# A change to a kernel

A Trainium2 kernel in Tile. Each change is traced through the code before it is run; then its result is given, and at the end why.

## The inputs

From the reference program:

~~~python
D_MODEL = 1024
BATCH = 1
SEQ = 128
DEPTH = 1
DEC_BATCH = 1
DEC_SEQ = 1024
PAST_LEN = 128
GRID_W = 64
CHUNK = 128
D_G = 1024
G_HEADS = 8
G_DIM = D_G // G_HEADS
D_RNN = 1024
LRU_HEADS = 16
LRU_DIM = D_RNN // LRU_HEADS
CONV_W = 4
CONV_PAD_L = 2
LRU_C = 8.0
D_FF = 4 * D_MODEL
N_MOD = 6
EPS = 1e-6
SPLITS = [D_G, 2 * D_G, 2 * D_G + D_RNN, 2 * D_G + 2 * D_RNN, 2 * D_G + 2 * D_RNN + D_MODEL]
IN_COLS = 2 * D_G + 2 * D_RNN + 2 * D_MODEL
kernel_name = "hybrid_gmlp_rglru_diffusion_step"
_drawn_inputs = setup_inputs
def setup_inputs(seed: int = 0) -> dict:
    key = jax.random.key(seed)
    ks = jax.random.split(key, 32)
    nrm = lambda k, s, sc: jax.random.normal(k, s, jnp.float32) * sc
    p_lam = jax.random.uniform(ks[20], (DEPTH, 2, D_RNN), jnp.float32, 0.9, 0.999)
    return {
        'x_prompt': nrm(ks[0], (BATCH, SEQ, D_MODEL), 1.0),
        'x_sample': nrm(ks[1], (DEC_BATCH, DEC_SEQ, D_MODEL), 1.0),
        'state_lru': nrm(ks[2], (DEC_BATCH, DEPTH, 2, D_RNN), 0.5),
        'c': nrm(ks[3], (DEC_BATCH, D_MODEL), 1.0),
        'c_ctx': nrm(ks[4], (D_MODEL,), 1.0),
        'w_ada': nrm(ks[5], (DEPTH, D_MODEL, N_MOD * D_MODEL), 0.5 * D_MODEL ** -0.5),
        'b_ada': nrm(ks[6], (DEPTH, N_MOD * D_MODEL), 0.01),
        'g_pre_mix': 1.0 + nrm(ks[7], (DEPTH, D_MODEL), 0.05),
        'g_post_mix': 1.0 + nrm(ks[8], (DEPTH, D_MODEL), 0.05),
        'g_pre_mlp': 1.0 + nrm(ks[9], (DEPTH, D_MODEL), 0.05),
        'g_post_mlp': 1.0 + nrm(ks[10], (DEPTH, D_MODEL), 0.05),
        'w_in': nrm(ks[11], (DEPTH, D_MODEL, IN_COLS), D_MODEL ** -0.5),
        'g_sgu': 1.0 + nrm(ks[12], (DEPTH, D_G), 0.05),
        'w_sp': nrm(ks[13], (DEPTH, G_HEADS, CHUNK, CHUNK), CHUNK ** -0.5),
        'b_sp': 1.0 + nrm(ks[14], (DEPTH, G_HEADS, CHUNK), 0.05),
        'conv_w': nrm(ks[15], (DEPTH, CONV_W, D_RNN), CONV_W ** -0.5),
        'conv_b': nrm(ks[16], (DEPTH, D_RNN), 0.01),
        'w_ra': nrm(ks[17], (DEPTH, 2, LRU_HEADS, LRU_DIM, LRU_DIM), LRU_DIM ** -0.5),
        'b_ra': nrm(ks[18], (DEPTH, 2, D_RNN), 0.1),
        'w_ri': nrm(ks[19], (DEPTH, 2, LRU_HEADS, LRU_DIM, LRU_DIM), LRU_DIM ** -0.5),
        'b_ri': nrm(ks[21], (DEPTH, 2, D_RNN), 0.1),
        'lam': jnp.log(p_lam) - jnp.log1p(-p_lam),
        'w_br_g': nrm(ks[22], (DEPTH, D_G, D_MODEL), D_G ** -0.5),
        'w_br_r': nrm(ks[23], (DEPTH, D_RNN, D_MODEL), D_RNN ** -0.5),
        'w_out': nrm(ks[24], (DEPTH, D_MODEL, D_MODEL), D_MODEL ** -0.5),
        'w_ff1': nrm(ks[25], (DEPTH, D_MODEL, D_FF), D_MODEL ** -0.5),
        'w_ff2': nrm(ks[26], (DEPTH, D_FF, D_MODEL), D_FF ** -0.5),
    }
def setup_inputs(seed=0):
    import zlib
    import numpy as np
    out = dict(_drawn_inputs(seed))
    spreads = {}
    factors = {'state_lru': 7.429,
     'g_post_mix': 4.33,
     'g_pre_mlp': 3.628,
     'g_post_mlp': 4.108,
     'g_sgu': 7.947,
     'b_sp': 8.0,
     'b_ra': 2.868}
    for name, (base, spread) in spreads.items():
        noise = np.random.default_rng([zlib.crc32(name.encode()), seed]).standard_normal(out[name].shape)
        drawn = base * np.exp(spread * noise) if base else spread * noise
        out[name] = __import__('jax').numpy.asarray(drawn.astype(out[name].dtype))
    for name, factor in factors.items():
        out[name] = (out[name] * factor).astype(out[name].dtype)
    return out
~~~

## The kernel

This version passes the check below. Parts that the changes do not touch are left out, as marked.

~~~python
from contextlib import ExitStack
import concourse.bass as bass
import concourse.tile as tile
from concourse import mybir
from concourse._compat import with_exitstack
from concourse.bass_isa import ReduceOp
F32 = mybir.dt.float32
F32R = mybir.dt.float32r
AF = mybir.ActivationFunctionType
ALU = mybir.AluOpType
PSUM = bass.MemoryType.PSUM
P = 128
D = 1024
KT = D // P
NS = 1024
NP = 128
NT = NS + NP
NTT = NT // P
CW = 384
NC3 = NT // CW
SLOTS = 48
V_CW, V_CB, V_BG, V_LAM, V_H0 = 0, 32, 40, 72, 88
V_GPM, V_GSG, V_C, V_GPL, V_BADA = 104, 112, 120, 136, 144
NV = 192
@with_exitstack
def tile_layer(ctx: ExitStack, tc: tile.TileContext, x, vec, rows, bsp, w_spT, ident_in, w_ada1, w_ada, w_in, w_gate,
               w_br_g, w_br_r, w_out, w_ff1, w_ff2, y_p, y_s, st_out):
    nc = tc.nc
    pe, act, dve, pool, sp = nc.tensor, nc.scalar, nc.vector, nc.gpsimd, nc.sync
    ctx.enter_context(tc.manual_schedule())
    cp = ctx.enter_context(tc.tile_pool(name="cp", bufs=1))
    up = ctx.enter_context(tc.tile_pool(name="up", bufs=SLOTS))
    cnt = [0]
    def U(name, dt=F32, shape=(P, NT)):
        cnt[0] += 1
        return up.tile(list(shape), dt, tag="u", name=f"{name}_{cnt[0]}")
    def C(name, shape, dt=F32):
        return cp.tile(list(shape), dt, tag=name, name=name)
    def f32(t):
        return t.bitcast(F32)
    def split(src, name, shape=(P, NT), eng=None):
        hi, lo = U(name + "h", F32R, shape), U(name + "l", F32R, shape)
        act.activation(hi, src, AF.Copy)
        (eng or dve).tensor_tensor(lo, src, f32(hi), op=ALU.subtract)
        return hi, lo
    def chunks(ap):
        return ap.rearrange("p (c n) -> p c n", c=NC3)
    d_mr = [tc.dram_tile([P, NT], F32, name=f"d_mr{j}") for j in range(KT)]
    d_yr = [tc.dram_tile([P, NT], F32, name=f"d_yr{j}") for j in range(KT - 1)]
    d_x1 = [tc.dram_tile([P, D], F32, name=f"d_xa{t}") for t in range(NTT)]
    d_mod = [[tc.dram_tile([1, D], F32, name=f"d_mod{m}{v}") for v in range(2)] for m in range(4)]
    V = C("V", [P, NV])
    ident = C("ident", [P, P])
    sp.dma_start(V, vec)
    sp.dma_start(ident, ident_in)
    expo = C("expo", [P, 16])
    pool.memset(expo, -0.5)
    sil = C("sil", [P, KT, 2])
    tmp16 = C("tmp16", [P, KT, 2])
    cv = V[:, V_C:V_C + 16].rearrange("p (v k) -> p k v", v=2)
    act.activation(tmp16, cv, AF.Tanh, scale=0.5)
    dve.scalar_tensor_tensor(sil, tmp16, 1.0, cv, op0=ALU.add, op1=ALU.mult)
    dve.tensor_scalar(sil, sil, 0.5, None, op0=ALU.mult)
    def rsqrt_mean(dst, ss, eps):
        pool.tensor_scalar(ss, ss, 1.0 / D, eps, op0=ALU.mult, op1=ALU.add)
        pool.tensor_tensor(dst, ss, expo[:, :dst.shape[-1]], op=ALU.pow)
    w_in_cols = {"u": 0, "xr": 16, "gr": 24, "ga": 32, "gb": 40}
    stream = []
    for j in range(KT):
        stream += [("xr", j), ("gr", j)]
    stream += [("gb", 0), ("gb", 1), ("gb", 2), ("gb", 3), ("gb", 4)]
    for j in range(KT):
        stream += [("br", j)] + ([("gb", j + 5)] if j + 5 < KT else [])
    stream += [("ga", j) for j in range(KT)]
    stream += [("u", j) for j in range(KT)]
    stream += [("bg", j) for j in range(KT)]
    stream += [("f1", j) for j in range(32)]
    def wsrc(kind, j):
        if kind in w_in_cols:
            return w_in[w_in_cols[kind] + j]
        return {"br": w_br_r, "bg": w_br_g, "f1": w_ff1}[kind][j]
    wraw, wconv, wopen = {}, {}, {}
    wpos = [0]
    def w_load(i):
        if i < len(stream) and i not in wraw:
            t = U("wr", F32, (P, D))
            sp.dma_start(t, wsrc(*stream[i]))
            wraw[i] = t
    def w_hi(i, eng=None):
        if i < len(stream) and i not in wconv:
            w_load(i)
            raw = wraw.pop(i)
            wraw[i] = None
            hi, lo = U("wh", F32R, (P, D)), U("wl", F32R, (P, D))
            if eng is None:
                act.activation(hi, raw, AF.Copy)
            else:
                eng.tensor_copy(hi, raw)
            wconv[i] = (hi, lo)
            wopen[i] = raw
    def w_lo(i, eng=None):
        if i in wopen:
            hi, lo = wconv[i]
            (eng or dve).tensor_tensor(lo, wopen.pop(i), f32(hi), op=ALU.subtract)
    def w_convert(i):
        w_hi(i)
        w_lo(i)
    def w_next(kind, j, ahead=True, load=True):
        i = wpos[0]
        assert stream[i] == (kind, j), (stream[i], kind, j)
        w_convert(i)
        wpos[0] += 1
        if load:
            w_load(i + 1)
            w_load(i + 2)
        if ahead:
            w_convert(i + 1)
        return wconv.pop(i)
    def kmm(ps, W, X, k, passes, cs=range(NC3)):
        for p in passes:
            w, v = ((W[0], 0), (W[0], 1), (W[1], 0))[p]
            for c in cs:
                pe.matmul(ps(c), w[:, k * P:(k + 1) * P], X[k][v](c), start=k == 0 and p == 0, stop=k == KT - 1 and p == 2)
    def colmm(ps, W, X, cs=range(NC3), ks=range(KT), between=None, at=()):
        n = 0
        for k in ks:
            for p in range(3):
                kmm(ps, W, X, k, (p,), cs)
                n += NC3
                if between is not None and n in at:
                    next(between)
    def acc(t):
        return lambda c: t[:, c * CW:(c + 1) * CW]
    A1B1 = C("A1B1", [P, 16, 2])
    B1, A1 = A1B1[:, 0:8, :], A1B1[:, 8:16, :]
    ss0, r0 = C("ss0", [P, 16]), C("r0", [P, 16])
    xT = [U("xT") for k in range(KT)]
    silp = U("silp", F32, (P, KT, P))
    pool.memset(silp, 0.0)
    dve.tensor_copy(silp[:, :, 0:2], sil)
    sils = U("sils", F32R, (P, KT, P))
# ... lines 142 to 145 left out
    for t in range(NTT):
        xt.append(U("x", F32, (P, D)))
        sp.dma_start(xt[t], x[t * P:(t + 1) * P, :])
    def ada1_load(g):
        for k in range(KT):
            wa[g, k] = U("wa", F32, (P, D))
            sp.dma_start(wa[g, k], w_ada1[g, k])
    ada1_load(0)
    def ada1_split(g, k, eng=None):
        return split(wa.pop((g, k)), "wa", (P, D), eng)
    def ada1_whole(k, pm):
        w = wa.pop((0, k))
        for q in range(2):
            pe.matmul(pm[q], silp[:, k, :], w[:, q * 512:(q + 1) * 512], start=k == 0, stop=False)
    def ada1(k, pm, w):
        for q in range(2):
            for i in range(2):
                pe.matmul(pm[q], sils[:, k, :], w[i][:, q * 512:(q + 1) * 512], start=k == 0 and i == 0,
                          stop=k == KT - 1 and i == 1)
    def ada1_rows(pm):
        mrow = U("mrow", F32, (4, 2, 512))
        dve.tensor_copy(mrow[:, 0, :], pm[0][:4, :])
        act.activation(mrow[:, 1, :], pm[1][:4, :], AF.Copy)
        return mrow
    def ada1_cols(g, mrow, pmt):
        for i in range(8):
            pe.transpose(pmt[:, i * 4:i * 4 + 4], mrow[:, i // 4, i % 4 * P:(i % 4 + 1) * P], ident[:4, :4])
        o = A1B1.rearrange("p (m g k) v -> p m g k v", m=2, g=2)[:, :, g]
        pt = pmt[:, :32].rearrange("p (m k w v) -> p m k w v", m=2, k=4, w=2)
        bias = V[:, V_BADA:V_BADA + 16].rearrange("p (m g k) -> p m g k", m=2, g=2)[:, :, g]
        dve.tensor_tensor(o, pt[:, :, :, 0], bias.unsqueeze(3).to_broadcast([P, 2, 4, 2]), op=ALU.add)
        dve.tensor_tensor(o, o, pt[:, :, :, 1], op=ALU.add)
        gain = V[:, V_GPM + g * 4:V_GPM + g * 4 + 4].unsqueeze(2).to_broadcast([P, 4, 2])
        dve.scalar_tensor_tensor(o[:, 1], o[:, 1], 1.0, gain, op0=ALU.add, op1=ALU.mult)
# ... lines 180 to 182 left out
    def small():
        lam = V[:, V_LAM:V_LAM + 16]
        act.activation(e1, lam, AF.Abs)
        act.activation(e1, e1, AF.Exp, scale=-1.0)
        dve.tensor_scalar(s1, e1, 2.0, None, op0=ALU.add)
        dve.reciprocal(s1, s1)
# ... lines 189 to 201 left out
    pq = pqs.enter_context(tc.tile_pool(name="pq", bufs=2, space=PSUM, reuse_waits="tile"))
    def P1(name):
        cnt[0] += 1
        return pq.tile([P, 512], F32, tag="p1", name=f"{name}_{cnt[0]}")
    pm1 = [P1("pm") for q in range(2)]
    def warm_up(n):
        for i in range(n):
            pe.matmul(pm1[0], sils[:, 0, :], sils[:, :4, :].rearrange("p k n -> p (k n)"), start=True, stop=True)
    with tc.tile_pool(name="p0", bufs=2, space=PSUM, reuse_waits="tile") as p0:
# ... lines 211 to 214 left out
        def x_norm(t):
            act.activation(junk[:, :D], xt[t], AF.Square, accum_out=ss0[:, t:t + 1])
            rsqrt_mean(r0[:, t:t + 1], ss0[:, t:t + 1], 1e-6)
        def x_scale(t):
            dve.tensor_scalar(xt[t], xt[t], r0[:, t:t + 1], None, op0=ALU.mult)
        pts = {}
        def x_transpose(c, ks):
            for k in ks:
                pts[c, k] = p0.tile([P, CW], F32, tag="pt", name=f"pt{c}_{k}", bufs=4)
                for t in range(3):
                    pe.transpose(pts[c, k][:, t * P:(t + 1) * P], xt[3 * c + t][:, k * P:(k + 1) * P], ident)
        def x_evict(c, ks):
            for k in ks:
                o, pt = xT[k][:, c * CW:(c + 1) * CW], pts.pop((c, k))
                if k % 3 == 1:
                    act.activation(o, pt, AF.Copy)
                else:
                    dve.tensor_copy(o, pt)
        pm = [p0.tile([P, 512], F32, tag="pm", name=f"pm{q}", bufs=2) for q in range(2)]
# ... lines 234 to 267 left out
        pmt = p0.tile([P, CW], F32, tag="pt", name="pmt", bufs=4)
        ada1_cols(0, mrow, pmt)
        warm_up(9)
    with tc.tile_pool(name="pa", bufs=2, space=PSUM, reuse_waits="tile") as pa:
        bank3 = [0]
        def P3(name):
            cnt[0] += 1
            bank3[0] ^= 1
            return pa.tile([P, NC3, 512], F32, tag=f"p3{bank3[0]}", name=f"{name}_{cnt[0]}", bufs=1)
        def pc(t):
            return lambda c: t[:, c, :CW]
        hT, X = [], []
        def modulate(k):
            h, hi, lo = xT[k], U("hh", F32R), U("hl", F32R)
            for v, s in ((0, slice(0, NS)), (1, slice(NS, NT))):
                A, B = A1[:, k, v:v + 1], B1[:, k, v:v + 1]
                for c in (slice(0, CW), slice(CW, NS)) if (k, v) == (0, 0) else (s,):
                    act.activation(hi[:, c], h[:, c], AF.Identity, scale=A, bias=B)
                dve.tensor_scalar(h[:, s], h[:, s], A, B, op0=ALU.mult, op1=ALU.add)
            dve.tensor_tensor(lo, h, f32(hi), op=ALU.subtract)
            xT[k] = None
            hT.append((hi, lo))
            X.append((acc(hi), acc(lo)))
        W0, W1 = w_next("xr", 0, ahead=False, load=False), w_next("gr", 0, ahead=False, load=False)
        px, pg = P3("xr"), P3("gr")
        def ada1_step(ks):
            for k in ks:
                ada1(k, pm1, ada1_split(1, k, pool if k % 2 else None))
        both = ((px, W0), (pg, W1))
        modulate(0)
        modulate(1)
        def k_both(k):
            for passes in ((0, 2), (1,)):
                for ps, W in both:
                    kmm(pc(ps), W, X, k, passes)
# ... lines 303 to 305 left out
        modulate(2)
        colmm(pc(px), W0, X, ks=(2,))
        ada1_step((4, 5))
        modulate(3)
# ... lines 310 to 315 left out
        modulate(4)
        colmm(pc(px), W0, X, ks=(3,))
        colmm(pc(pg), W1, X, ks=(3,))
        k_both(4)
        del mrow, silp, sils, pm
        for k in range(5, KT):
            modulate(k)
            colmm(pc(px), W0, X, ks=(k,))
            colmm(pc(pg), W1, X, ks=(k,))
        del W0, W1
        w_convert(2)
        def gate_hi(j):
            raw = U("gwr", F32, (P, 512))
            sp.dma_start(raw, w_gate[j])
            w = U("gw", F32R, (P, 1024))
            pool.tensor_copy(w[:, :512], raw)
            return raw, w
        def gate_lo(raw, w):
            dve.tensor_tensor(w[:, 512:], raw, f32(w[:, :512]), op=ALU.subtract)
            return w
        def col_matmul(kind, j, between=None, at=(), ahead=False):
            W = w_next(kind, j, ahead=ahead)
            ps = P3(kind)
            colmm(pc(ps), W, X, between=between, at=at)
            return ps
        def xr_evict(ps):
            xr = U("xr")
            act.activation(chunks(xr), ps[:, :, :CW], AF.Copy)
            return xr
        def conv(j, xr):
            xc = U("xc")
            w = lambda k: V[:, V_CW + k * 8 + j:V_CW + k * 8 + j + 1]
            dve.tensor_scalar(xc, xr, w(2), V[:, V_CB + j:V_CB + j + 1], op0=ALU.mult, op1=ALU.add)
            for s, e in ((0, NS), (NS, NT)):
                for k, d in ((0, -2), (1, -1), (3, 1)):
                    a, b = max(s, s - d), min(e, e - d)
                    dve.scalar_tensor_tensor(xc[:, a:b], xr[:, a + d:b + d], w(k), xc[:, a:b], op0=ALU.mult, op1=ALU.add)
            return xc
        def gates(j, gw, xs):
            th = []
            def steps():
                for d in range(2):
                    th.extend([U("th"), U("th")])
                    for h in range(2):
                        ps = P3("g")
                        bank3[0] ^= 1
                        i = d * 2 + h
                        for w in range(2):
                            for c in range(NC3):
                                pe.matmul(ps[:, c, :CW], gw[:, w * 512 + i * P:w * 512 + (i + 1) * P], acc(xs[h])(c),
                                          start=w == 0, stop=w == 1)
                        col = (d * KT + j) * 2 + h
                        o = slice(h * 64, h * 64 + 64)
                        for g in range(2):
                            q = slice(g * 64, g * 64 + 64)
                            act.activation(chunks(th[2 * d + (g ^ h)][o, :]), ps[q, :, :CW], AF.Tanh, scale=0.5,
                                           bias=hbg[q, col:col + 1])
                        yield
            return th, steps()
        def head_hi(xc, xs, h):
            o = slice(h * 64, h * 64 + 64)
            act.activation(xs[h][o, :], xc[o, :], AF.Copy)
        def head_lo(xc, xs):
            for h in range(2):
                o, r = slice(h * 64, h * 64 + 64), slice(64 - h * 64, 128 - h * 64)
                dve.tensor_tensor(xs[h][r, :], xc[o, :], f32(xs[h][o, :]), op=ALU.subtract)
        def decay_tanh(j, th, d):
            tp = U("tp")
            c = slice(d * 8 + j, d * 8 + j + 1)
            act.activation(tp, th[2 * d], AF.Tanh, scale=sp2[:, c], bias=sp2[:, c])
            return tp
        def decay_exp(j, th, d):
            c = slice(d * 8 + j, d * 8 + j + 1)
            act.activation(th[2 * d], th[2 * d], AF.Exp, scale=sp4n[:, c], bias=sp4n[:, c])
        def decay(th, tps):
            for d in range(2):
                a = th[2 * d]
                dve.scalar_tensor_tensor(a, a, 1.0, tps[d], op0=ALU.add, op1=ALU.mult)
                dve.tensor_scalar(a, a, -1.0, 1.0, op0=ALU.mult, op1=ALU.add)
        def norm_act(tps):
            ms = [U("m") for d in range(2)]
            for d in range(2):
                act.activation(ms[d], tps[d], AF.Sqrt, scale=0.25)
            return ms
        def scan(j, d, xc, th, m):
            a, thi = th[2 * d], th[2 * d + 1]
            dve.scalar_tensor_tensor(m, m, 2.5e-7, xc, op0=ALU.max, op1=ALU.mult)
            dve.scalar_tensor_tensor(m, thi, 1.0, m, op0=ALU.add, op1=ALU.mult)
            dve.scalar_tensor_tensor(m, a, 1.0, m, op0=ALU.add, op1=ALU.mult)
            for s, e in ((0, NS), (NS, NT)):
                init = V[:, V_H0 + d * 8 + j:V_H0 + d * 8 + j + 1] if s == 0 else 0.0
                o, aa, bb = thi[:, s:e], a[:, s:e], m[:, s:e]
                if d:
                    o, aa, bb = o[:, ::-1], aa[:, ::-1], bb[:, ::-1]
                dve.tensor_tensor_scan(o, aa, bb, init, op0=ALU.mult, op1=ALU.add)
            last = NS if d else NT - 1
            pool.tensor_copy(states[:, d * 8 + j:d * 8 + j + 1], thi[:, last:last + 1])
        def finish(j, th, eng):
            h = th[1]
            eng.tensor_tensor(h, h, th[3], op=ALU.add)
            y = U("yr")
            eng.tensor_tensor(y, h, gg.pop(j), op=ALU.mult)
            if j + 1 < KT:
                pool.dma_start(d_yr[j], y)
            else:
                yr[j] = y
        def gelu(ps):
            gg = U("gg")
            act.activation(chunks(gg), ps[:, :, :CW], AF.Gelu_apprx_tanh)
            return gg
        def gb_tanh(ps):
            t = U("tb")
            act.activation(chunks(t), ps[:, :, :CW], AF.Tanh, scale=0.5)
            return t
        yr, yrs = {}, []
        warm = C("warm", [P, 1])
        pool.memset(warm, 0.0)
        gg, xcs, tb = {}, {}, {}
        def yr_load(js):
            for j in js:
                yr[j] = U("yrl")
                sp.dma_start(yr[j], d_yr[j])
        def yr_split(js):
            for j in js:
                yrs.append(split(yr.pop(j), "yr"))
        raw, gw = gate_hi(0)
        w_hi(3)
        w_lo(3)
        small()
        gate_lo(raw, gw)
        xr = xr_evict(px)
        gg[0] = gelu(pg)
        del px, pg
        xc = conv(0, xr)
        xs = [U("xs", F32R), U("xs", F32R)]
        for h in range(2):
            head_hi(xc, xs, h)
        head_lo(xc, xs)
        pgr = prev = steps = late = None
        def inner(steps, j, th, tps, nxt):
            next(steps)
            if nxt:
                head_hi(*nxt, 0)
            yield
            next(steps)
            if nxt:
                head_hi(*nxt, 1)
            yield
            for s in steps:
                yield
        for j in range(KT + 1):
            more = j + 1 < KT
            kx, kg = ((("xr", j + 1), ("gr", j + 1)) if more else (("gb", 2 * (j + 1 - KT)), ("gb", 2 * (j + 1 - KT) + 1)))
            if pgr and j < KT:
                gg[j] = gelu(pgr)
            px = col_matmul(*kx, between=steps, at=(12, 30))
            if prev:
                xcp, thp, tps = prev
                for d in range(2):
                    tps.append(decay_tanh(j - 1, thp, d))
                for d in range(2):
                    decay_exp(j - 1, thp, d)
            if more:
                xr = xr_evict(px)
                xcn = conv(j + 1, xr)
                nxt = xcn, [U("xs", F32R), U("xs", F32R)]
            else:
                tb[kx[1]] = gb_tanh(px)
                nxt = None
            if prev:
                ms, tpp = norm_act(tps), tps
            act.activation(warm, warm, AF.Gelu_apprx_tanh)
            if j < KT:
                th, steps = gates(j, gw, xs)
                steps = inner(steps, j, th, [], nxt)
                del xs
            else:
                steps = None
            del px
            pgr = col_matmul(*kg, between=steps, at=(30, 54))
            i = wpos[0]
            w_hi(i, pool)
            w_lo(i)
            w_hi(i + 1, pool)
            if more:
                raw, gw = gate_hi(j + 1)
            if late:
                finish(*late)
                late = None
            if prev:
                decay(thp, tpp)
                scan(j - 1, 0, xcp, thp, ms[0])
                del tpp
            w_lo(i + 1)
            if more:
                gate_lo(raw, gw)
                del raw
                head_lo(*nxt)
            if prev:
                scan(j - 1, 1, xcp, thp, ms[1])
                late = j - 1, thp, pool if j < KT else dve
                del xcp, thp, ms
            if j == KT - 1:
                yr_load(range(3))
                tb[1] = gb_tanh(pgr)
                yr_split(range(3))
            if j < KT:
                prev = xc, th, []
                del th
            if more:
                xc, xs = nxt
            del nxt
        yr_load(range(3, KT - 1))
        tb[3] = gb_tanh(pgr)
        finish(*late)
        del xc, prev, pgr, xr, gw, xcn, steps, late, tps
        yr_split(range(3, KT - 1))
        tb[4] = gb_tanh(col_matmul("gb", 4))
        yr_split((KT - 1,))
        pst = P1("pst")
        pe.transpose(pst[:16, :P], states, ident)
        sto = C("sto", [16, P])
        act.activation(sto, pst[:16, :P], AF.Copy)
        sp.dma_start(st_out, sto)
        rowt = {}
        def ada_load(m, k):
            raw = U("wa", F32, (P, D))
            sp.dma_start(raw, w_ada[k * P:(k + 1) * P, (2 + m) * D:(3 + m) * D])
            return raw
        ada_ready = {}
        ada_sums, ada_rows = [], []
        def ada_row():
            for m, v, t in ada_rows:
                sp.dma_start(d_mod[m][v], t[0:1, :])
            ada_rows.clear()
            if ada_sums:
                m, v, t = ada_sums.pop(0)
                o = U("adr", F32, (P, D))
                pool.partition_all_reduce(o, t, P, ReduceOp.add)
                ada_rows.append((m, v, o))
        def ada_steps():
            raws = [ada_load(0, k) for k in range(2)]
            yield
            for i in range(16):
                m = i // 4
                if i % 4 == 0:
                    a = [U("ada", F32, (P, D)) for v in range(2)]
                for k, raw in enumerate(raws):
                    for v in range(2):
                        sc = sil[:, i % 4 * 2 + k, v:v + 1]
                        if i % 4 == 0 and k == 0:
                            dve.tensor_scalar(a[v], raw, sc, None, op0=ALU.mult)
                        else:
                            dve.scalar_tensor_tensor(a[v], raw, sc, a[v], op0=ALU.mult, op1=ALU.add)
                raws, raw = None, None
# ... lines 571 to 575 left out
                yield
        ada = ada_steps()
        next(ada)
        wv = {}
        def wv_load(h, k):
            raw = U("wvr", F32, (P, 512))
            sp.dma_start(raw, w_in[48 + h * 4 + k // 2, :, (k % 2) * 512:(k % 2 + 1) * 512])
            w = U("wv", F32R, (P, 1024))
            act.activation(w[:, :512], raw, AF.Copy)
            dve.tensor_tensor(w[:, 512:], raw, f32(w[:, :512]), op=ALU.subtract)
            wv[h, k] = w
        Y = [(acc(h), acc(l)) for h, l in yrs]
        for j in range(KT):
            W = w_next("br", j)
            ps = P3("br")
            colmm(pc(ps), W, Y)
            mr = U("mr")
            dve.scalar_tensor_tensor(chunks(mr), chunks(tb.pop(j)), 1.0, ps[:, :, :CW], op0=ALU.add, op1=ALU.mult)
            sp.dma_start(d_mr[j], mr)
            ada_row()
            next(ada)
            if j + 5 < KT:
                tb[j + 5] = gb_tanh(col_matmul("gb", j + 5, ahead=True))
                ada_row()
                next(ada)
        del Y, yrs, mr
        tha = []
        def ga_matmul(j):
            W = w_next("ga", j)
            ps = P3("ga")
            colmm(pc(ps), W, X)
            t = U("ta")
            act.activation(chunks(t), ps[:, :, :CW], AF.Tanh, scale=0.5)
            tha.append(t)
        ga_matmul(0)
        ada_row()
        next(ada)
        for k in range(4):
            wv_load(0, k)
        ga_matmul(1)
        for k in range(4, KT):
            wv_load(0, k)
        ada_row()
        next(ada)
        vt = []
        ssv, rv = C("ssv", [P, KT, NTT]), C("rv", [P, 16])
        for h in range(2):
            vt += [U("v", F32, (P, NTT, P)) for g in range(4)]
            for t in range(NTT):
                if h == 0 and t < KT:
                    wv_load(1, t)
                ps = P1("pv")
                for k in range(KT):
                    xh, xl = hT[k][0][:, t * P:(t + 1) * P], hT[k][1][:, t * P:(t + 1) * P]
                    pe.matmul(ps, xh, wv[h, k][:, :512], start=k == 0, stop=False)
                    pe.matmul(ps, xh, wv[h, k][:, 512:], start=False, stop=False)
                    pe.matmul(ps, xl, wv[h, k][:, :512], start=False, stop=k == KT - 1)
                for g in range(4):
                    act.activation(vt[h * 4 + g][:, t, :], ps[:, g * P:(g + 1) * P], AF.Gelu_apprx_tanh)
            for g in range(h * 4, h * 4 + 4):
                jk = U("jk", F32, (P, NTT, P))
                act.activation(jk, vt[g], AF.Square)
                dve.reduce_sum(ssv[:, g, :], jk, axis=mybir.AxisListType.X)
        wv.clear()
        ssum = C("ssum", [P, NTT])
        wsp = U("wsp", F32, (P, KT, P))
        sp.dma_start(wsp, w_spT)
        bspt = U("bsp", F32, (P, KT, P))
        sp.dma_start(bspt, bsp.to_broadcast([P, KT * P]).rearrange("p (g q) -> p g q", g=KT))
        for j in range(2, KT):
            ga_matmul(j)
            ada_row()
            next(ada, None)
            if j == 2:
                dve.reduce_sum(ssum, ssv.rearrange("p g t -> p t g"), axis=mybir.AxisListType.X)
                rsqrt_mean(rv[:, :NTT], ssum, 1e-6)
            for g in ((0, 1, 2) if j == 2 else (j,)):
                dve.tensor_tensor(vt[g], vt[g], rv[:, :NTT].unsqueeze(2).to_broadcast([P, NTT, P]), op=ALU.mult)
        yg, ygs = [], []
        def yg_split(gs):
            for g in gs:
                ygs.append(split(yg[g], "yg"))
                yg[g] = None
        for g in range(KT):
            pss = P3("s")
            for n in range(NTT):
                pe.matmul(pss[:, n // 3, (n % 3) * P:(n % 3 + 1) * P], vt[g][:, n, :], wsp[:, g, :], start=True, stop=True)
            vt[g] = None
            s = U("s")
            act.activation(chunks(s), pss[:, :, :CW], AF.Copy, scale=V[:, V_GSG + g:V_GSG + g + 1])
            s3 = s.rearrange("p (n q) -> p n q", n=NTT)
            dve.tensor_tensor(s3, s3, bspt[:, g:g + 1, :].to_broadcast([P, NTT, P]), op=ALU.add)
            W = w_next("u", g)
# ... lines 669 to 672 left out
            gu = U("gu")
            act.activation(chunks(gu), ps[:, :, :CW], AF.Gelu_apprx_tanh)
            dve.tensor_tensor(s, s, gu, op=ALU.mult)
            yg.append(s)
            del s, s3, gu
        del wsp, bspt, X, hT
        yg_split(range(4, KT))
        Y = [(acc(h), acc(l)) for h, l in ygs]
        GRP = ((0, 3), (3, 6), (6, 8))
        def KC(name):
            return [[[U(name + "h", F32R, (P, 3, CW)), U(name + "l", F32R, (P, 3, CW))] for c in range(NC3)] for g in range(3)]
        def kc(T, k, c, w):
            return T[k // 3][c][w][:, k % 3, :]
        wo = {}
        def wo_load(h, k):
            raw = U("wor", F32, (P, 512))
            sp.dma_start(raw, w_out[k * P:(k + 1) * P, h * 512:(h + 1) * 512])
            w = U("wo", F32R, (P, 1024))
            act.activation(w[:, :512], raw, AF.Copy)
            dve.tensor_tensor(w[:, 512:], raw, f32(w[:, :512]), op=ALU.subtract)
            wo[h, k] = w
        mg = [None] * 3
        mrl = {0: None}
        def mr_load(j):
            mrl[j] = U("mrl")
            sp.dma_start(mrl[j], d_mr[j])
        mr_load(0)
        for j in range(KT):
            last = j == KT - 1
            W = w_next("bg", j, ahead=not last, load=not last)
            if j >= KT - 3:
                for k in ((0, 1), (2, 3), (4, 5, 6, 7))[j - KT + 3]:
                    wo_load(0, k)
            if j + 1 < KT:
                mr_load(j + 1)
            ps = P3("bg")
            colmm(pc(ps), W, Y)
            t = tha[j]
            tha[j] = None
            dve.scalar_tensor_tensor(chunks(t), chunks(t), 1.0, ps[:, :, :CW], op0=ALU.add, op1=ALU.mult)
            dve.tensor_tensor(t, t, mrl.pop(j), op=ALU.add)
            if j % 3 == 0:
                mg[j // 3] = [[U("mgh", F32R, (P, 3, CW)), U("mgl", F32R, (P, 3, CW))] for c in range(NC3)]
            for c in range(NC3):
                act.activation(kc(mg, j, c, 0), acc(t)(c), AF.Copy)
                dve.tensor_tensor(kc(mg, j, c, 1), acc(t)(c), f32(kc(mg, j, c, 0)), op=ALU.subtract)
        del Y, ygs, t
    pqs.close()
    with tc.tile_pool(name="pb", bufs=8, space=PSUM, reuse_waits="tile") as pb:
        def P1(name):
            cnt[0] += 1
            return pb.tile([P, 512], F32, tag="p1", name=f"{name}_{cnt[0]}")
# ... lines 725 to 727 left out
        for v in range(2):
            for m in (1, 2):
                sp.dma_start(AB2[:, (m - 1) * 2 + v, :], d_mod[m][v].rearrange("o (k p) -> p (o k)", p=P))
        def grow(m, v):
            t, b, g = (U("grow", F32, (P, D)) for i in range(3))
            i = 0 if m == 0 else 1
            sp.dma_start(t, d_mod[m][v].to_broadcast([P, D]))
            sp.dma_start(b, rows[i:i + 1, :].to_broadcast([P, D]))
            sp.dma_start(g, rows[i + 2:i + 3, :].to_broadcast([P, D]))
            dve.tensor_tensor(t, t, b, op=ALU.add)
            dve.tensor_tensor(t, t, g, op=ALU.mult)
            return t
        sse, rse = C("sse", [P, 2 * NTT, 2]), C("rse", [P, 2 * NTT])
        h2 = [[None] * NC3 for _ in range(3)]
        def x_load(t):
            xx = U("xe", F32, (P, D))
            sp.dma_start(xx, x[t * P:(t + 1) * P, :])
            return xx
        xe = {0: x_load(0), 1: x_load(1)}
        def finish_e(t, xn):
            c, o = t // 3, (t % 3) * P
            v = 1 if t == NTT - 1 else 0
            if t % 3 == 0:
                for g in range(3):
                    h2[g][c] = [U("h2h", F32R, (P, 3, CW)), U("h2l", F32R, (P, 3, CW))]
            hf = U("h2f", F32, (P, KT, P))
            for g, (k0, k1) in enumerate(GRP):
# ... lines 755 to 757 left out
                for k in range(k0, k1):
                    act.activation(hf[:, k, :], ps[:, (k - k0) * P:(k - k0 + 1) * P], AF.Identity,
                                   scale=A2[v][:, k:k + 1], bias=B2[v][:, k:k + 1])
                dst = [h2[g][c][w][:, :k1 - k0, o:o + P] for w in range(2)]
                act.activation(dst[0], hf[:, k0:k1, :], AF.Copy)
                dve.tensor_tensor(dst[1], hf[:, k0:k1, :], f32(dst[0]), op=ALU.subtract)
        PRE = 2
        X2 = [((lambda c, k=k: kc(h2, k, c, 0)), (lambda c, k=k: kc(h2, k, c, 1))) for k in range(KT)]
        def pf(ps):
            return lambda c: ps[c][:, :CW]
        pend = None
        for t in range(NTT):
# ... lines 770 to 784 left out
            for h in range(2):
# ... lines 786 to 791 left out
                act.activation(jk[:, h * 512:(h + 1) * 512], ps[h], AF.Square, accum_out=sse[:, t, h:h + 1])
                if t == NTT - 1 and h == 0:
                    del w
                    for k in range(KT):
                        del wo[0, k]
                    for i in range(PRE):
                        w_convert(wpos[0] + i)
            if t % 3 == 2:
                for g in range(3):
                    mg[g][c] = None
            if t == NTT - 1:
                wo.clear()
                del w
            G = G1p if t == NTT - 1 else G1
            dve.tensor_tensor(sse[:, t, 0:1], sse[:, t, 0:1], sse[:, t, 1:2], op=ALU.add)
            rsqrt_mean(rse[:, t:t + 1], sse[:, t, 0:1], 4e-6)
            xx = xe.pop(t)
            for h in range(2):
                s = slice(h * 512, (h + 1) * 512)
                dve.scalar_tensor_tensor(jk[:, s], ps[h], rse[:, t:t + 1], G[:, s], op0=ALU.mult, op1=ALU.mult)
            dve.tensor_tensor(xx, xx, jk, op=ALU.add)
            sp.dma_start(d_x1[t], xx)
            if pend is not None:
                finish_e(*pend)
            act.activation(jk, xx, AF.Square, accum_out=sse[:, NTT + t, 0:1])
            rsqrt_mean(rse[:, NTT + t:NTT + t + 1], sse[:, NTT + t, 0:1], 1e-6)
            xn = U("xn", F32, (P, D))
            act.activation(xn, xx, AF.Copy, scale=rse[:, NTT + t:NTT + t + 1])
            pend = (t, xn)
            del xx, jk
        del G1, G1p, G
        pre = []
        for i in range(PRE):
            W = w_next("f1", i, ahead=False)
            ps = [P1("pf") for c in range(NC3)]
            if i == PRE - 1:
                colmm(pf(ps), W, X2, cs=(0,))
                w_convert(wpos[0])
                finish_e(*pend)
                colmm(pf(ps), W, X2, cs=(1,))
            else:
                colmm(pf(ps), W, X2, cs=range(2))
            pre.append((W, ps))
        del pend, xn
        for W, ps in pre:
            colmm(pf(ps), W, X2, cs=(2,))
        pre = [ps for W, ps in pre]
        del W
        NH = 32
        accs = [None] * NTT
        ssf, rf, ssl = C("ssf", [P, NTT]), C("rf", [P, NTT]), C("ssl", [P, 2])
        def ff1(i):
            if i < PRE:
                ps = pre[i]
            else:
                W = w_next("f1", i)
                ps = [P1("pf") for c in range(NC3)]
                colmm(pf(ps), W, X2)
            f = U("f")
            for c in range(NC3):
                act.activation(f[:, c * CW:(c + 1) * CW], ps[c][:, :CW], AF.Relu)
            dve.tensor_tensor(f, f, f, op=ALU.mult)
            return split(f, "f")
        def w2_load(i):
            raw = U("w2r", F32, (P, D))
            sp.dma_start(raw, w_ff2[i * P:(i + 1) * P, :])
            hi, lo = U("w2h", F32R, (P, D)), U("w2l", F32R, (P, D))
            act.activation(hi, raw, AF.Copy)
            dve.tensor_tensor(lo, raw, f32(hi), op=ALU.subtract)
            return hi, lo
        x1l = {}
        def x1_load(t):
            x1l[t] = U("xl", F32, (P, D))
            sp.dma_start(x1l[t], d_x1[t])
        def norm_sum(t):
            a, u = accs[t], U("ag", F32, (P, D))
            jk = U("jk", F32, (P, D))
            act.activation(jk, a, AF.Square, accum_out=ssf[:, t:t + 1])
            rsqrt_mean(rf[:, t:t + 1], ssf[:, t:t + 1], 1e-6)
            dve.tensor_tensor(u, a, G2p if t == NTT - 1 else G2, op=ALU.mult)
            accs[t] = u
        def norm_out(t):
            u, xl = accs[t], x1l.pop(t)
            if t + 3 < NTT:
                x1_load(t + 3)
            dve.scalar_tensor_tensor(xl, u, rf[:, t:t + 1], xl, op0=ALU.mult, op1=ALU.add)
            sp.dma_start(y_p if t == NTT - 1 else y_s[t * P:(t + 1) * P, :], xl)
        def norm_last(t):
            a, xl, jk, u = accs[t], x1l.pop(t), U("jk", F32, (P, D)), U("ag", F32, (P, D))
            def half(h):
                s = slice(h * 512, (h + 1) * 512)
                act.activation(jk[:, s], a[:, s], AF.Square, accum_out=ssl[:, h:h + 1])
                dve.tensor_tensor(u[:, s], a[:, s], G2p[:, s], op=ALU.mult)
            def out():
                pool.tensor_tensor(ssf[:, t:t + 1], ssl[:, 0:1], ssl[:, 1:2], op=ALU.add)
                rsqrt_mean(rf[:, t:t + 1], ssf[:, t:t + 1], 1e-6)
                for h in range(2):
                    s = slice(h * 512, (h + 1) * 512)
                    dve.scalar_tensor_tensor(xl[:, s], u[:, s], rf[:, t:t + 1], xl[:, s], op0=ALU.mult, op1=ALU.add)
                    sp.dma_start(y_p[:, s], xl[:, s])
# ... lines 892 to 924 left out
        def ff2_mm(ps, f, w, t, h, start, stop):
            fh, fl = (v[:, t * P:(t + 1) * P] for v in f)
            wh, wl = (v[:, h * 512:(h + 1) * 512] for v in w)
            pe.matmul(ps, fh, wh, start=start, stop=False)
            pe.matmul(ps, fh, wl, start=False, stop=False)
            pe.matmul(ps, fl, wh, start=False, stop=stop)
        groups = [(2 * i, 2 * i + 1) for i in range(14)] + [tuple(range(28, 32))]
        prev = None
# ... lines 933 to 948 left out
def kernel(**inputs):
# ... lines 950 to 952 left out
    I = {k: np.asarray(v) for k, v in inputs.items()}
    def ch(a):
        return a.reshape(-1, KT, P).transpose(2, 0, 1).reshape(P, -1)
    def cols(w):
        k, n = w.shape
        return w.reshape(k // P, P, n // P, P).transpose(2, 1, 0, 3).reshape(n // P, P, k)
    br, bi = I["b_ra"][0].reshape(2, KT, 2, 64), I["b_ri"][0].reshape(2, KT, 2, 64)
# ... lines 960 to 967 left out
    wv = w_in[:, D:2 * D].reshape(KT // 2, 2, P, 2, 512).transpose(3, 0, 2, 1, 4).reshape(KT, P, D)
# ... lines 969 to 992 left out
    args = [nc.dram_tensor(k, a.shape, mybir.dt.from_np(a.dtype), kind="ExternalInput").ap() for k, a in arrays.items()]
    outs = (("y_p", (NP, D)), ("y_s", (NS, D)), ("st_out", (16, P)))
    args += [nc.dram_tensor(n, s, F32, kind="ExternalOutput").ap() for n, s in outs]
# ... lines 996 to 1000 left out
~~~

## The check

Each version is built for the chip and then run in the instruction-level simulator with its race detector on. The run must end, and the outputs must be finite and agree with the reference within bounds. A version can fail by a data race, a semaphore race, a deadlock, NaN or inf, wrong values, a read of memory that it has not written, or a refusal by the build. The simulator fills memory that was never written with NaN and refuses most reads of bytes that still belong to an earlier tile. Tile gives a tile its slot at its first write; tiles of one tag take their slots in the order in which the code first writes them, while other ready work may be reordered; a deadlock over slots is found when the kernel is built. The race detector takes semaphore waits and drains, with what follows from them, as order. Queue order serves between TensorE's matmuls and transposes, except in the row-tile case below; on another engine it does not order a compute instruction's write after an earlier compute instruction's read, whatever the distance. It also counts as data races, when nothing orders them, two engines on one PSUM bank and 32-partition quadrant, reads included; two matmuls from different row tiles of one tiling mode into one bank and quadrant; and two Pool instructions in which different Q7 cores both read or both write the same 16 partitions, the cores being counted from each operand's start partition. A wait on an engine's compute instruction covers its earlier compute instructions. Most reads of SBUF or PSUM bytes last written under another tensor's name are refused, padding included.

## Change 1, to the kernel above

~~~diff
--- before.py
+++ after.py
@@ -47,6 +47,8 @@
         return ap.rearrange("p (c n) -> p c n", c=NC3)
     d_mr = [tc.dram_tile([P, NT], F32, name=f"d_mr{j}") for j in range(KT)]
     d_yr = [tc.dram_tile([P, NT], F32, name=f"d_yr{j}") for j in range(KT - 1)]
+    d_ta = [tc.dram_tile([P, NT], F32, name=f"d_ta{j}") for j in range(KT)]
+    d_tb = [tc.dram_tile([P, NT], F32, name=f"d_tb{j}") for j in range(KT)]
     d_x1 = [tc.dram_tile([P, D], F32, name=f"d_xa{t}") for t in range(NTT)]
     d_mod = [[tc.dram_tile([1, D], F32, name=f"d_mod{m}{v}") for v in range(2)] for m in range(4)]
     V = C("V", [P, NV])
@@ -67,11 +69,10 @@
     w_in_cols = {"u": 0, "xr": 16, "gr": 24, "ga": 32, "gb": 40}
     stream = []
     for j in range(KT):
-        stream += [("xr", j), ("gr", j)]
-    stream += [("gb", 0), ("gb", 1), ("gb", 2), ("gb", 3), ("gb", 4)]
-    for j in range(KT):
-        stream += [("br", j)] + ([("gb", j + 5)] if j + 5 < KT else [])
-    stream += [("ga", j) for j in range(KT)]
+        stream += [("xr", j), ("gr", j)] + ([("gb", j - 1)] if j else [])
+    stream += [("gb", KT - 1)] + [("ga", j) for j in range(4)]
+    stream += [("br", j) for j in range(KT)]
+    stream += [("ga", j) for j in range(4, KT)]
     stream += [("u", j) for j in range(KT)]
     stream += [("bg", j) for j in range(KT)]
     stream += [("f1", j) for j in range(32)]
@@ -410,27 +411,31 @@
                 dve.tensor_tensor_scan(o, aa, bb, init, op0=ALU.mult, op1=ALU.add)
             last = NS if d else NT - 1
             pool.tensor_copy(states[:, d * 8 + j:d * 8 + j + 1], thi[:, last:last + 1])
-        def finish(j, th, eng):
+        def finish(j, th):
             h = th[1]
-            eng.tensor_tensor(h, h, th[3], op=ALU.add)
+            dve.tensor_tensor(h, h, th[3], op=ALU.add)
             y = U("yr")
-            eng.tensor_tensor(y, h, gg.pop(j), op=ALU.mult)
+            dve.tensor_tensor(y, h, gg.pop(j), op=ALU.mult)
             if j + 1 < KT:
-                pool.dma_start(d_yr[j], y)
+                sp.dma_start(d_yr[j], y)
             else:
                 yr[j] = y
         def gelu(ps):
             gg = U("gg")
             act.activation(chunks(gg), ps[:, :, :CW], AF.Gelu_apprx_tanh)
             return gg
-        def gb_tanh(ps):
-            t = U("tb")
+        def gate_tanh(ps, name):
+            t = U(name)
             act.activation(chunks(t), ps[:, :, :CW], AF.Tanh, scale=0.5)
             return t
+        def gb_tanh(j, ps):
+            sp.dma_start(d_tb[j], gate_tanh(ps, "tb"))
+        def ga_tanh(j, ps):
+            sp.dma_start(d_ta[j], gate_tanh(ps, "ta"))
         yr, yrs = {}, []
         warm = C("warm", [P, 1])
         pool.memset(warm, 0.0)
-        gg, xcs, tb = {}, {}, {}
+        gg, xcs = {}, {}
         def yr_load(js):
             for j in js:
                 yr[j] = U("yrl")
@@ -465,9 +470,7 @@
                 yield
         for j in range(KT + 1):
             more = j + 1 < KT
-            kx, kg = ((("xr", j + 1), ("gr", j + 1)) if more else (("gb", 2 * (j + 1 - KT)), ("gb", 2 * (j + 1 - KT) + 1)))
-            if pgr and j < KT:
-                gg[j] = gelu(pgr)
+            kx, kg = (("xr", j + 1), ("gr", j + 1)) if more else (("gb", j), ("ga", 0)) if j < KT else (("ga", 1), ("ga", 2))
             px = col_matmul(*kx, between=steps, at=(12, 30))
             if prev:
                 xcp, thp, tps = prev
@@ -478,9 +481,13 @@
             if more:
                 xr = xr_evict(px)
                 xcn = conv(j + 1, xr)
+                del xr
                 nxt = xcn, [U("xs", F32R), U("xs", F32R)]
             else:
-                tb[kx[1]] = gb_tanh(px)
+                if j < KT:
+                    gb_tanh(j, px)
+                else:
+                    ga_tanh(1, px)
                 nxt = None
             if prev:
                 ms, tpp = norm_act(tps), tps
@@ -493,12 +500,12 @@
                 steps = None
             del px
             pgr = col_matmul(*kg, between=steps, at=(30, 54))
-            i = wpos[0]
-            w_hi(i, pool)
-            w_lo(i)
-            w_hi(i + 1, pool)
             if more:
-                raw, gw = gate_hi(j + 1)
+                gg[j + 1] = gelu(pgr)
+                w_convert(wpos[0])
+            else:
+                ga_tanh(kg[1], pgr)
+            del pgr
             if late:
                 finish(*late)
                 late = None
@@ -506,18 +513,26 @@
                 decay(thp, tpp)
                 scan(j - 1, 0, xcp, thp, ms[0])
                 del tpp
-            w_lo(i + 1)
+            if more:
+                raw, gw = gate_hi(j + 1)
+                pgb = col_matmul("gb", j)
+                gb_tanh(j, pgb)
+                del pgb
+            i = wpos[0]
+            w_hi(i)
+            w_lo(i)
+            w_hi(i + 1)
             if more:
                 gate_lo(raw, gw)
                 del raw
                 head_lo(*nxt)
+            w_lo(i + 1)
             if prev:
                 scan(j - 1, 1, xcp, thp, ms[1])
-                late = j - 1, thp, pool if j < KT else dve
+                late = j - 1, thp
                 del xcp, thp, ms
             if j == KT - 1:
                 yr_load(range(3))
-                tb[1] = gb_tanh(pgr)
                 yr_split(range(3))
             if j < KT:
                 prev = xc, th, []
@@ -526,11 +541,10 @@
                 xc, xs = nxt
             del nxt
         yr_load(range(3, KT - 1))
-        tb[3] = gb_tanh(pgr)
         finish(*late)
-        del xc, prev, pgr, xr, gw, xcn, steps, late, tps
+        del xc, prev, gw, xcn, steps, late, tps
         yr_split(range(3, KT - 1))
-        tb[4] = gb_tanh(col_matmul("gb", 4))
+        ga_tanh(3, col_matmul("ga", 3))
         yr_split((KT - 1,))
         pst = P1("pst")
         pe.transpose(pst[:16, :P], states, ident)
@@ -585,38 +599,36 @@
             dve.tensor_tensor(w[:, 512:], raw, f32(w[:, :512]), op=ALU.subtract)
             wv[h, k] = w
         Y = [(acc(h), acc(l)) for h, l in yrs]
+        tbl = {}
+        def tb_load(j):
+            if j < KT:
+                tbl[j] = U("tbl")
+                sp.dma_start(tbl[j], d_tb[j])
+        def ada_step():
+            ada_row()
+            next(ada, None)
+        tb_load(0)
         for j in range(KT):
             W = w_next("br", j)
+            tb_load(j + 1)
             ps = P3("br")
             colmm(pc(ps), W, Y)
             mr = U("mr")
-            dve.scalar_tensor_tensor(chunks(mr), chunks(tb.pop(j)), 1.0, ps[:, :, :CW], op0=ALU.add, op1=ALU.mult)
+            dve.scalar_tensor_tensor(chunks(mr), chunks(tbl.pop(j)), 1.0, ps[:, :, :CW], op0=ALU.add, op1=ALU.mult)
             sp.dma_start(d_mr[j], mr)
-            ada_row()
-            next(ada)
-            if j + 5 < KT:
-                tb[j + 5] = gb_tanh(col_matmul("gb", j + 5, ahead=True))
-                ada_row()
-                next(ada)
+            ada_step()
+            if j % 2 == 0:
+                ada_step()
         del Y, yrs, mr
-        tha = []
         def ga_matmul(j):
             W = w_next("ga", j)
             ps = P3("ga")
             colmm(pc(ps), W, X)
-            t = U("ta")
-            act.activation(chunks(t), ps[:, :, :CW], AF.Tanh, scale=0.5)
-            tha.append(t)
-        ga_matmul(0)
-        ada_row()
-        next(ada)
-        for k in range(4):
+            ga_tanh(j, ps)
+        ga_matmul(4)
+        for k in range(KT):
             wv_load(0, k)
-        ga_matmul(1)
-        for k in range(4, KT):
-            wv_load(0, k)
-        ada_row()
-        next(ada)
+        ada_step()
         vt = []
         ssv, rv = C("ssv", [P, KT, NTT]), C("rv", [P, 16])
         for h in range(2):
@@ -624,6 +636,8 @@
             for t in range(NTT):
                 if h == 0 and t < KT:
                     wv_load(1, t)
+                if h == 1 and t in (1, 4, 7):
+                    ada_step()
                 ps = P1("pv")
                 for k in range(KT):
                     xh, xl = hT[k][0][:, t * P:(t + 1) * P], hT[k][1][:, t * P:(t + 1) * P]
@@ -632,24 +646,24 @@
                     pe.matmul(ps, xl, wv[h, k][:, :512], start=False, stop=k == KT - 1)
                 for g in range(4):
                     act.activation(vt[h * 4 + g][:, t, :], ps[:, g * P:(g + 1) * P], AF.Gelu_apprx_tanh)
+            for k in range(KT):
+                del wv[h, k]
             for g in range(h * 4, h * 4 + 4):
                 jk = U("jk", F32, (P, NTT, P))
                 act.activation(jk, vt[g], AF.Square)
                 dve.reduce_sum(ssv[:, g, :], jk, axis=mybir.AxisListType.X)
-        wv.clear()
         ssum = C("ssum", [P, NTT])
         wsp = U("wsp", F32, (P, KT, P))
         sp.dma_start(wsp, w_spT)
         bspt = U("bsp", F32, (P, KT, P))
         sp.dma_start(bspt, bsp.to_broadcast([P, KT * P]).rearrange("p (g q) -> p g q", g=KT))
-        for j in range(2, KT):
+        for j in range(5, KT):
             ga_matmul(j)
-            ada_row()
-            next(ada, None)
-            if j == 2:
+            ada_step()
+            if j == 5:
                 dve.reduce_sum(ssum, ssv.rearrange("p g t -> p t g"), axis=mybir.AxisListType.X)
                 rsqrt_mean(rv[:, :NTT], ssum, 1e-6)
-            for g in ((0, 1, 2) if j == 2 else (j,)):
+            for g in range(3 * (j - 5), min(3 * (j - 4), KT)):
                 dve.tensor_tensor(vt[g], vt[g], rv[:, :NTT].unsqueeze(2).to_broadcast([P, NTT, P]), op=ALU.mult)
         yg, ygs = [], []
         def yg_split(gs):
@@ -692,10 +706,12 @@
             dve.tensor_tensor(w[:, 512:], raw, f32(w[:, :512]), op=ALU.subtract)
             wo[h, k] = w
         mg = [None] * 3
-        mrl = {0: None}
+        mrl, tal = {}, {}
         def mr_load(j):
             mrl[j] = U("mrl")
             sp.dma_start(mrl[j], d_mr[j])
+            tal[j] = U("tal")
+            sp.dma_start(tal[j], d_ta[j])
         mr_load(0)
         for j in range(KT):
             last = j == KT - 1
@@ -707,8 +723,7 @@
                 mr_load(j + 1)
             ps = P3("bg")
             colmm(pc(ps), W, Y)
-            t = tha[j]
-            tha[j] = None
+            t = tal.pop(j)
             dve.scalar_tensor_tensor(chunks(t), chunks(t), 1.0, ps[:, :, :CW], op0=ALU.add, op1=ALU.mult)
             dve.tensor_tensor(t, t, mrl.pop(j), op=ALU.add)
             if j % 3 == 0:
~~~

### Trace

1. The hunks, in order.
- Two lists of DRAM tiles, `d_ta` and `d_tb`, 8 each of `[P, NT]` F32.
- `stream` is reordered: gb(j-1) follows gr(j), then gb7, ga0..3, br0..7, ga4..7.
- `finish` moves from Pool or Vector to Vector only, and its store from the Pool queue to SP.
- `gb_tanh` and `ga_tanh` now store their tile to DRAM instead of keeping it in `tb` or `tha`.
- The main loop: three column matmuls per trip while `more` holds, `gelu` right after `gr`, and weight conversions on Scalar instead of Pool.
- The tail: ga3 replaces gb4.
- The br loop: reloads `tbl`, with 12 `ada_step` calls.
- The v section: `ga_matmul(4)`, three ada steps at h == 1, and `del wv[h, k]`.
- The ga loop over 5..7: normalises `vt` in threes.
- The bg loop: `tal` reloads `d_ta`.

2. Does the consumption order match `stream`, given `assert stream[i] == (kind, j)`? Before the loop, xr0 and gr0 take entries 0 and 1. Trip 0 takes xr1, gr1, gb0 (2, 3, 4). Trip 3 takes xr4, gr4, gb3. Trip 6 takes xr7, gr7, gb6. Trip 7 has `("gb", j), ("ga", 0)`, so gb7 and ga0. Trip 8 takes ga1 and ga2, and the tail takes ga3. Then come br0..7, ga4, ga5..7, u, bg. The order matches.

3. Is each weight converted exactly once and before use? `w_convert(2)` and `w_hi(3)` precede trip 0. `w_next` for xr1 loads entry 4 and gr1 loads 5, so `w_convert(wpos[0])` converts 4 (gb0) from its own raw tile. gb0 loads 6; `w_hi(i)` and `w_hi(i + 1)` convert 5 and 6, each closed by `w_lo`. Trip 7 converts ga1 and ga2; trip 8 converts ga3 and br0. The guard `i not in wconv` keeps each conversion single.

4. PSUM banks: `P3` alternates two three-bank tiles, and a gate step toggles once more to restore `bank3`. Say px takes set b; pgr takes 1-b and pgb takes b. In the next trip px takes 1-b, and its gate steps at 12 and 30 use b, which pgb held; `gb_tanh(j, pgb)` precedes that. pgr then takes b and its gate steps at 30 and 54 use 1-b, last read by `xr_evict(px)`. In trip 7 there is no pgb: pgr (ga0) is on 1-b, px of trip 8 is on b, and gates 3 and 4 use 1-b after `ga_tanh(kg[1], pgr)`. Every reuse has its eviction earlier in the code, and Tile supplies the waits.

5. Do the gate generators still run to their end? `colmm` raises n by 3 up to 72, so 12, 30 and 54 are hit. Each trip j < 8 consumes two steps in pgr and two in the next px. pgb passes no generator. Two directions times two heads, four steps, the last two at trip 8 in ga1; closed.

6. Slots of tag u, 48. In a middle trip during pgr: hT 16, xc 1, th 4, xs 2, next xc and xs 3, xcp 1, thp 4, tps 2, ms 2, the late th, gg 3, W 2, raw weights 2, gw 1. With all four late th tiles counted this is 47. After gr's W goes it is 45; `gg[j + 1]` makes 46, gb's hi and lo 48, its raw goes (47), and `y` in `finish` makes 48. Fits, with nothing left over; counting only th[1] and th[3] of the late pair it is 46.

7. After `finish`, the late tiles, one gg and y go. `gate_hi` adds 2, one raw weight is loaded, tb adds 1, and decay and the first scan free tiles. No allocation there depends on a later release. At px time `xr`, xcn and ms are present but not th of this trip, so the sum is smaller. `del xr` drops a handle that used to linger.

8. End of trip 7: hT 16, xc 1, th 4, xs 2, late th up to 4, gg 2, weights 4, gw 1 make 34, then yr 3 and splits 6 give at most 43. The removed `tb` tiles make the tail lighter than it was.

9. The SP queue now carries the d_yr and d_tb stores; can it block itself? The store in `finish` waits for Vector; the gb matmul behind it uses a raw tile loaded during px. The d_tb store waits for the tanh on pgb, whose weights are converted already. The xr and gr raws of the next trip are loaded in gb's `w_next`, before that store. No instruction ahead waits on one behind.

10. Are the DRAM reads after the writes? d_yr[0..2] are stored in trips 2..4 and read at trip 7. d_yr[6] is stored by `finish` of trip 8 and read by `yr_load(range(3, KT - 1))`, after it in code; yr[7] stays on chip. d_tb[7] is stored in trip 7, read in the br loop. d_ta[7] is stored in the ga loop, before `mr_load(7)`. Each `d_tb` and `d_ta` tile is written whole through `gate_tanh`, and Tile tracks these dependencies.

11. ada: step calls are 12 in the br loop, 1 after ga4, 3 in the v section, 3 in the ga loop: 19. The old count is 8 + 3 + 2 + 6 = 19. The body of `ada_steps` is partly left out; with sixteen trips visible, calls 17 to 19 drain the last two sums and store the last row. `next(ada, None)` tolerates exhaustion.

12. Slots in the br loop: hT 16, splits 16, weights 5, tbl 2 against up to five tb before. Ada needs about the same. In the v section at h = 0: hT 16, wv 16, vt 4, weights 3, wvr 1, ada about 6, total 46, two less than with the two tha tiles. At h = 1 wv 8 and vt 8 make it smaller.

13. `del wv[h, k]` runs after all nine t of that h, so the matmuls have been recorded; h = 1 reads `wv[1, k]`, loaded during h = 0. `vt` ranges are 0..2, 3..5, 6..7, all eight once, with rv computed at j = 5 first.

14. bg loop: tha held 8-j tiles; now tal holds at most two, tal[7] beside mrl[7] at the end. At j = 6 and 7 the numbers are equal to the old ones, earlier lower. `scalar_tensor_tensor` on t has SBUF and PSUM inputs as before, one PSUM operand, legal on Vector.

15. Names: `pgr` and `xr` are gone before the final `del`, which no longer lists them; `late` is two elements and `finish` takes two. `tha` and `tb` have no printed use left.

16. Pool and Vector hazards: `finish` writes th[1] on Vector after `pool.tensor_copy` read its last column. They are different engines, so Tile emits the semaphore for the write after read. Values are unchanged: the same tanh goes through a F32 round trip.

17. Weighing: no certain fault was found. The riskiest place is the slot total around `gg[j + 1] = gelu(pgr)` and `w_convert(wpos[0])` ahead of `finish`, 48 at the most, closed by `finish(*late)` needing only the one slot that the raw weight gives back. A slot deadlock is the chief remaining risk; the forecast is a pass.

Verdict before the run: it passes the check (chance of passing: 81 in 100).

### Result

The version passed the check. It also gave the right result on a Trainium2 chip.

## Why change 1 passed

A near version deadlocked:

~~~text
DeadlockException: Deadlock detected!
Tile wv_524_4757 (needed by I-4758, InstActivation from kernel.py::596) is waiting for a slot of tag 'u' of pool 'up' (bufs=48); all of that tag's slots are held by ada_457_4243, ada_500_4569, ada_501_4570, adr_499_4567, hh_56_448, hh_58_456, hh_68_531, hh_74_563, hh_84_614, hh_86_657, hh_88_682, hh_90_707, hl_57_449, hl_59_457, hl_69_532, hl_75_564, hl_85_615, hl_87_658, hl_89_683, hl_91_708, ta_341_3282, ta_364_3431, ta_369_3513, ta_390_3645, ta_482_4525, v_504_4581, v_505_4582, v_506_4583, v_507_4584, wa_502_4575, wa_503_4577, wh_479_4448, wl_480_4449, wr_478_4446, wv_484_4529, wv_486_4534, [cut]
[cut]
~~~

From that version to this one:

~~~diff
--- before.py
+++ after.py
@@ -48,4 +48,5 @@
     d_mr = [tc.dram_tile([P, NT], F32, name=f"d_mr{j}") for j in range(KT)]
     d_yr = [tc.dram_tile([P, NT], F32, name=f"d_yr{j}") for j in range(KT - 1)]
+    d_ta = [tc.dram_tile([P, NT], F32, name=f"d_ta{j}") for j in range(KT)]
     d_tb = [tc.dram_tile([P, NT], F32, name=f"d_tb{j}") for j in range(KT)]
     d_x1 = [tc.dram_tile([P, D], F32, name=f"d_xa{t}") for t in range(NTT)]
@@ -430,5 +431,6 @@
         def gb_tanh(j, ps):
             sp.dma_start(d_tb[j], gate_tanh(ps, "tb"))
-        tha = []
+        def ga_tanh(j, ps):
+            sp.dma_start(d_ta[j], gate_tanh(ps, "ta"))
         yr, yrs = {}, []
         warm = C("warm", [P, 1])
@@ -486,5 +488,5 @@
                     gb_tanh(j, px)
                 else:
-                    tha.append(gate_tanh(px, "ta"))
+                    ga_tanh(1, px)
                 nxt = None
             if prev:
@@ -503,5 +505,5 @@
                 w_convert(wpos[0])
             else:
-                tha.append(gate_tanh(pgr, "ta"))
+                ga_tanh(kg[1], pgr)
             del pgr
             if late:
@@ -543,5 +545,5 @@
         del xc, prev, gw, xcn, steps, late, tps
         yr_split(range(3, KT - 1))
-        tha.append(gate_tanh(col_matmul("ga", 3), "ta"))
+        ga_tanh(3, col_matmul("ga", 3))
         yr_split((KT - 1,))
         pst = P1("pst")
@@ -623,5 +625,5 @@
             ps = P3("ga")
             colmm(pc(ps), W, X)
-            tha.append(gate_tanh(ps, "ta"))
+            ga_tanh(j, ps)
         ga_matmul(4)
         for k in range(KT):
@@ -705,8 +707,10 @@
             wo[h, k] = w
         mg = [None] * 3
-        mrl = {0: None}
+        mrl, tal = {}, {}
         def mr_load(j):
             mrl[j] = U("mrl")
             sp.dma_start(mrl[j], d_mr[j])
+            tal[j] = U("tal")
+            sp.dma_start(tal[j], d_ta[j])
         mr_load(0)
         for j in range(KT):
@@ -720,6 +724,5 @@
             ps = P3("bg")
             colmm(pc(ps), W, Y)
-            t = tha[j]
-            tha[j] = None
+            t = tal.pop(j)
             dve.scalar_tensor_tensor(chunks(t), chunks(t), 1.0, ps[:, :, :CW], op0=ALU.add, op1=ALU.mult)
             dve.tensor_tensor(t, t, mrl.pop(j), op=ALU.add)
~~~

The place where the near version broke is the first half of the v section, where tag `u` has 48 slots (`SLOTS = 48`). At its last `wv_load`, slots are held by hT 16, `wv` 16 with one `wvr`, v 4, weights 3 and ada 6, which is 46.

The new stream runs ga0 to ga4 before that section. Keeping those gates on chip would add five tiles, giving 51. What prevents it is `sp.dma_start(d_ta[j], gate_tanh(ps, "ta"))`, with `tal[j] = U("tal")` reloading in the bg loop.

The near version had `tha.append(gate_tanh(ps, "ta"))`. Its message lists five ta tiles among the holders. It also lists sixteen hh and hl, four v, three weight tiles and six ada, adr and wa tiles, 34 in all. By the order of the `U` and `P1` calls, wv_524 is the tile of `wv_load(1, 5)`. Thirteen `wv` and one `wvr` fill the other 14 slots (likely, since that part of the list is cut).

No `wv[0, k]` can go before all nine t have used it, under `tc.manual_schedule()` the gelus from t = 5 on stand behind this blocked activation on Scalar and the last matmuls wait for them, and the five ta wait for bg, so no slot comes free. The original kernel had only ga0 and ga1 before that section, which is 48 by the same count. The deciding rule, 48 slots per tag with all holders live, comes from the code and the message.

The trace in hindsight. The forecast was right, and step 12 decided it: its 46 agrees with the holders in the message.

Step 6 is false: "th 4". During `pgr` only two generator steps run, both d = 0, so this trip has 2 th tiles. Its sum becomes 45, and 46 at `finish`, not 48 "with nothing left over". Step 8 repeats "th 4"; 2 exist there.

Step 9, "xr and gr raws of the next trip are loaded in gb's `w_next`", is false for xr: `w_load(i + 2)` in gr's `w_next` loads it.

Step 17 takes over "48 at the most" and names that spot as riskiest; the near version broke in the v section.

Step 11 leans on the partly left-out `ada_steps`. The result settles the doubts over slots and ada calls.

To carry over. When a reordering moves matmuls whose results stay in a shared tag past a section that fills that tag, recount the live tiles in that section, including every result kept for a later loop.
